# A change to a kernel

A Trainium2 kernel in raw Bass. Each change is traced through the code before it is run; then its result is given, and at the end why.

## The inputs

From the reference program:

~~~python
D_MODEL = 1024
BATCH = 1
SEQ = 128
DEPTH = 2
DEC_BATCH = 1
DEC_SEQ = 512
PAST_LEN = 128
GRID_W = 64
ML_HEADS = 4
ML_HEAD_DIM = 128
ML_WIDTH = ML_HEADS * ML_HEAD_DIM
ML_CHUNK = 64
CV_WIDTH = 512
CV_TAPS = 3
NA_HEADS = 8
NA_HEAD_DIM = 64
NA_WIDTH = NA_HEADS * NA_HEAD_DIM
NA_WIN_ROWS = 8
NA_WIN_COLS = 16
NA_QBLOCK = 16
NA_KBAND = 32
N_BRANCH = 3
N_EXPERTS = 16
EC_CAPACITY_FACTOR = 2
MOE_FF = 1024
ROPE_BASE = 10000.0
NORM_EPS = 1e-6
PROJ_SIZES = (ML_WIDTH, ML_WIDTH, ML_WIDTH, ML_WIDTH, 2 * ML_HEADS, 2 * ML_HEADS,
              CV_WIDTH, CV_WIDTH, CV_WIDTH, NA_WIDTH, NA_WIDTH, NA_WIDTH, N_BRANCH * D_MODEL)
PROJ_WIDTH = sum(PROJ_SIZES)
kernel_name = 'hybrid_mlstm_conv_natten_ec_diffusion_step'
~~~

The reference program's inputs, by name, type and shape:

~~~text
x_prompt: float32 [1, 128, 1024]
x_sample: float32 [1, 512, 1024]
c: float32 [1, 1024]
cache_ctx_k: float32 [1, 2, 128, 8, 64]
cache_ctx_v: float32 [1, 2, 128, 8, 64]
state_mlstm_c: float32 [1, 2, 2, 4, 128, 128]
state_mlstm_n: float32 [1, 2, 2, 4, 128]
state_mlstm_m: float32 [1, 2, 2, 4]
c_ctx: float32 [1024]
ada_w: float32 [2, 1024, 6144]
ada_b: float32 [2, 6144]
norm1_g: float32 [2, 1024]
norm2_g: float32 [2, 1024]
w_in: float32 [2, 1024, 8208]
b_in: float32 [2, 8208]
ml_fbias: float32 [2, 2, 4]
ml_out_g: float32 [2, 512]
cv_w: float32 [2, 3, 512]
na_q_g: float32 [2, 64]
na_k_g: float32 [2, 64]
na_rpb: float32 [2, 8, 15, 31]
w_pa: float32 [2, 512, 1024]
w_pb: float32 [2, 512, 1024]
w_pc: float32 [2, 512, 1024]
w_o: float32 [2, 1024, 1024]
w_router: float32 [2, 1024, 16]
w_gate: float32 [2, 16, 1024, 1024]
w_up: float32 [2, 16, 1024, 1024]
w_down: float32 [2, 16, 1024, 1024]
~~~

## The kernel

This version passes the check below. Parts that the changes do not touch are left out, as marked.

~~~python
import concourse.bass as bass
from concourse import mybir
from contextlib import ExitStack
import numpy as np
F32 = mybir.dt.float32
F32R = mybir.dt.float32r
ALU = mybir.AluOpType
ACT = mybir.ActivationFunctionType
AX = mybir.AxisListType
P = 128
D = 1024
KD = D // P
DEPTH = 2
TP, TS = 128, 512
T = TP + TS
HALF = T // 2
NTILE = T // P
GRID = 64
ROWS = TS // GRID
HM = 4
HN, DN = 8, 64
WB = 512
KB = WB // P
NBLK, QB, KBAND = 4, 16, 32
NE, FF = 16, 1024
CAP_P, CAP_S = 2 * TP // NE, 2 * TS // NE
# ... lines 27 to 41 left out
Q_BV = 98
NPRM = Q_BV + 2 * WB
B_MQ, B_MK, B_MO, B_CB, B_CC, B_CH, B_NQ, B_NK, B_GT = 0, 4, 12, 16, 20, 24, 28, 32, 40
K_ID, K_ONE, K_BLK, K_ROT, K_COS, K_SIN = 0, 128, 256, 384, 512, 1024
K_TRI, K_IOTA, K_SEL = 1536, 1792, 1856
NCONST = 1858
NSLOT = 4
CHUNK = 2048
CC = CHUNK // KD
# ... lines 51 to 56 left out
R_CONV = R_NV + 2
R_MERGE = R_CONV + 6
R_O = R_MERGE + 18
R_EXP = R_O + 4
# ... lines 61 to 63 left out
SPLITS = list(range(R_MQ, R_MERGE)) + [R_MERGE + 3 * (g // 2) + 2 * (g % 2) for g in range(12)] \
    + list(range(R_O, R_O + 4))
MIX_SPLITS = len(SPLITS)
assert MIX_SPLITS % 2 == 0
RING_LAYER = R_EXP + FFN_CHUNKS
assert ADA_FIRST == 2 * NSLOT and FFN_CHUNKS % NW == 0
# ... lines 70 to 72 left out
def ring_slot(l, q):
    return (l * RING_LAYER + q) % NSLOT
def ring_uses(l, q):
    return (l * RING_LAYER + q) // NSLOT
# ... lines 77 to 79 left out
assert ada_of(3 * KD - 1)[-1] == len(ADA_ALL) - 1
class Signal:
    def __init__(self, sem, per_layer, unit=1):
        self.sem, self.per_layer, self.unit = sem, per_layer, unit
    def at(self, l, k):
        return self.sem, (l * self.per_layer + k) * self.unit
def step_program(nc, xT, cond, const, prm, rowp, biasT, ckT, cv, c0, ada_w, w_in, w_pa, w_pb, w_pc,
                 w_o, w_router, w_gate, w_up, w_down, yT, new_k, new_v, new_cn, new_m, nv_dram, x_dram):
    with ExitStack() as ctx:
        def sb(name, shape, dtype=F32):
            return ctx.enter_context(nc.sbuf_tensor(name, shape, dtype))
        def signal(name, per_layer, unit=1):
# ... lines 92 to 97 stand in the diff
        with nc.sbuf_tensor("x", [P, KD, T], F32) as x:
            pass
        h_hi = sb("h_hi", [P, KD, T], F32R)
        with nc.sbuf_tensor("h", [P, KD, T], F32) as h:
            pass
        with nc.sbuf_tensor("w_third", [P, 2, CHUNK], F32R) as w_third:
# ... lines 104 to 110 stand in the diff
        silu_c = sb("silu_c", [P, KD, 32])
        apar = sb("apar", [P, DEPTH, NADA])
        mod = sb("mod", [P, DEPTH, 48, 2])
# ... lines 114 to 125 left out
        ARENA, FF_REST = 21760, 1408
        arena_space = ExitStack()
        arena = arena_space.enter_context(nc.sbuf_tensor("arena", [P, ARENA], F32))
        arena_space.close()
        M_HI = 11520
        with ExitStack() as overlay:
# ... lines 132 to 137 stand in the diff
        xg_lo = sb("xg_lo", [P, KD, 4, CAP], F32R)
        act_hi = sb("act_hi", [P, KD, CAP], F32R)
        act_lo = sb("act_lo", [P, KD, CAP], F32R)
        pick_s = sb("pick_s", [P, NTILE - 1, 4, CAP_S], F32R)
        pick_p = sb("pick_p", [P, 4, 32], F32R)
        scat_s = sb("scat_s", [P, TS], F32R)
# ... lines 144 to 146 left out
        FF_AT = ARENA - FF_REST
        ps = ctx.enter_context(nc.psum_tensor("ps", [P, 8, 512], F32))
        def view(at, *shape, store=arena, size=ARENA):
            n = int(np.prod(shape))
            assert at + n <= size
            a = store[:, at:at + n]
            if len(shape) == 1:
                return a
            names = "abcd"[:len(shape)]
            return a.rearrange("p (%s) -> p %s" % (" ".join(names), " ".join(names)),
                               **{c: s for c, s in zip(names, shape)})
        ident = cst[:, K_ID:K_ID + P]
        ones = cst[:, K_ONE:K_ONE + P]
        blkones = cst[:, K_BLK:K_BLK + P]
        rotate = cst[:, K_ROT:K_ROT + P]
        cosT = cst[:, K_COS:K_COS + TS]
        sinT = cst[:, K_SIN:K_SIN + TS]
        iota = cst[:, K_IOTA:K_IOTA + CAP_S]
        def tri(d):
            return cst[:, K_TRI + d * P:K_TRI + (d + 1) * P]
# ... lines 167 to 170 left out
        select = cst[:, K_SEL:K_SEL + 2]
        ada_slot = view(7040, 2, CHUNK)
        assert 7040 + 2 * CHUNK <= M_HI
        Y_TOP = ARENA - KB * T
        y_ml = view(Y_TOP, KB, T)
        y_na = view(Y_TOP - KB * T, KB, T)
        y_cv = view(Y_TOP - 2 * KB * T, KB, T)
# ... lines 178 to 190 left out
        rope_tmp = view(W_AT + 2560, TS)
        vw = view(W_AT, 8, VX)
        ktok = rstd[:, 0:WB].rearrange("p (a b) -> p a b", a=HM)
        qi = view(W_AT + 4096, 2, TS)
# ... lines 195 to 199 left out
        assert H_AT + HM * NTILE + 8 <= Y_TOP
        h_ml = view(Y_TOP, HM, NTILE, P)
# ... lines 202 to 208 left out
        vband = view(11264, 2, 2, WB)
        probT = view(13312, 2, NKEY)
        att_tok = rstd[:, 0:WB]
        NA_C = 14080
        cks = view(NA_C, KB, P)
        cvs = view(NA_C + 512, WB)
        nvp = view(NA_C + 1024, WB)
        nvst = view(NA_C + 1536, 2, WB)
        assert NA_C + 2560 <= Y_TOP - KB * T
        cc_t = view(0, KB, T)
# ... lines 219 to 224 stand in the diff
        def ff(at, *shape):
            return view(at, *shape, store=arena_rest, size=FF_REST)
        scat_p = ff(0, TP)
# ... lines 228 to 241 left out
        slot_landed = [semaphore(f"slot{s}_landed") for s in range(NSLOT)]
        slot_used = [semaphore(f"slot{s}_used") for s in range(NSLOT)]
# ... lines 244 to 266 left out
        unit_full = signal("unit_full", 1)
# ... lines 268 to 305 left out
        yml_ready = signal("yml_ready", KB)
# ... lines 307 to 319 left out
        att_ps = signal("att_ps", 5)
        att_scaled = signal("att_scaled", 5)
        out_turned = signal("out_turned", 5)
# ... lines 323 to 329 stand in the diff
        tok_copied = signal("tok_copied", 10)
        logit_ps = signal("logit_ps", 1)
        logit_shift = signal("logit_shift", 1)
# ... lines 333 to 368 left out
        pool_passed = semaphore("pool_passed")
# ... lines 370 to 386 left out
        U_GATE, U_ADA, U_Y = [], {}, []
        for i in range(3 * KD):
# ... lines 389 to 391 left out
            U_Y.append(unit("dve", 1))
# ... lines 393 to 402 left out
        unit_full.per_layer = full_before[-1]
        act_emptied.per_layer = act_before[-1]
        dve_emptied.per_layer = dve_before[-1]
        def bank(u):
            return 2 * (u % 4)
        def filled(l, u):
            return unit_full.at(l, full_before[u] + 1)
# ... lines 410 to 428 left out
        def triple(c):
            return c // 3, slice(c % 3 * VX, c % 3 * VX + VX)
# ... lines 431 to 433 left out
        def ff_slot(l, g):
            return ring_slot(l, R_EXP + g)
        def ff_landed(l, g):
            return slot_landed[ff_slot(l, g)], (ring_uses(l, R_EXP + g) + 3) * 16
        def ff_lo_ready(l, g):
            return slot_used[ff_slot(l, g)], ring_uses(l, R_EXP + g) + 1
# ... lines 440 to 451 left out
        def _(sp):
            def load(l, q, src):
                s = ring_slot(l, q)
                if l == 0 and q < NSLOT:
                    sp.wait_ge(ada_ps, ADA_FIRST - NSLOT + q + 1)
                else:
                    sp.wait_ge(slot_used[s], ring_uses(l, q))
                n = src.shape[2]
                dst = ring[:, s, 0:src.shape[1] * n].rearrange("p (k n) -> p k n", n=n)
                sp.dma_start(dst, src).then_inc(slot_landed[s], 16)
            def rows_of(w, c, n=CC):
                return w.rearrange("(k p) n -> p k n", p=P)[:, :, c:c + n]
            sp.dma_start(cond_in[:, :, :], cond.rearrange("(k p) c -> p k c", p=P)).then_inc(cond_loaded, 16)
            for n in range(ADA_FIRST):
                if n >= NSLOT:
                    sp.wait_ge(ada_ps, n - NSLOT + 1)
                sp.dma_start(ring[:, n % NSLOT, :].rearrange("p (k n) -> p k n", n=CC),
                             rows_of(ada_w[0, :, :], CC * n)).then_inc(slot_landed[n % NSLOT], 16)
            for l in range(DEPTH):
# ... lines 471 to 479 left out
                for j in range(2):
                    for b, c in enumerate((C_CC, C_CH, C_CB)):
                        load(l, R_CONV + 3 * j + b, rows_of(win_l, c + CC * j))
                for b, w in enumerate((w_pa, w_pb, w_pc)):
                    for j in range(2):
                        first = R_MERGE + 6 * b + 3 * j
# ... lines 486 to 488 left out
                for j in range(4):
                    load(l, R_O + j, rows_of(w_o[l, :, :], CC * j))
                for e in range(NE):
                    for c, (w, kh, nh) in enumerate(expert_chunks):
# ... lines 493 to 495 left out
        def _(pool):
            def split(l, q0, count=2):
                first = SPLITS.index(q0)
                for si in range(first, first + count):
                    q, b = SPLITS[si], si % 2
                    s = ring_slot(l, q)
                    n = KD * GC if R_G <= q < R_G + 2 else CHUNK
                    pool.wait_ge(slot_landed[s], (ring_uses(l, q) + 3) * 16)
                    pool.wait_ge(hi_used[b], l * (MIX_SPLITS // 2) + si // 2 + 1)
                    pool.wait_ge(lo_used[b], l * (MIX_SPLITS // 2) + si // 2 + 1)
                    pool.sem_inc(pool_passed, 1)
                    pool.tensor_copy(w_hi[:, b, 0:n], ring[:, s, 0:n]).then_inc(hi_ready, 1)
# ... lines 508 to 513 stand in the diff
                if l:
                    pool.dma_start(x_dram, x[:, :, :]).then_inc(x_saved.sem, 16)
                pool.dma_start(par[:, :], prm[l, :, NADA:]).then_inc(params_in.sem, 16)
                pool.dma_start(rowpar[:, :], rowp[l, :, :]).then_inc(params_in.sem, 16)
# ... lines 518 to 523 stand in the diff
                split(l, R_MV)
                pool.wait_ge(*rows_ready.at(l, 1))
                pool.sem_inc(pool_passed, 1)
# ... lines 527 to 530 left out
                pool.sem_inc(pool_passed, 1)
                pool.dma_start(new_cn[l, :, :, :].rearrange("g d v -> d g v"), cout).then_inc(state_out.sem, 16)
                pool.wait_ge(*nd_ready.at(l, 2 * HM))
                pool.sem_inc(pool_passed, 1)
# ... lines 535 to 539 left out
                for t in range(NTILE):
                    pool.wait_ge(*nv_staged.at(l, t + 1))
                    pool.sem_inc(pool_passed, 1)
                    if t == 0:
                        pool.wait_ge(*head_normed.at(l, 8))
                        pool.sem_inc(pool_passed, 1)
# ... lines 546 to 553 left out
                pool.sem_inc(pool_passed, 1)
# ... lines 555 to 562 left out
                for n in (2, 3):
                    pool.wait_ge(*att_ps.at(l, n))
                    pool.sem_inc(pool_passed, 1)
                    band_load(n)
                split(l, R_CONV + 2, SPLITS.index(R_O) + 2 - SPLITS.index(R_CONV + 2))
                pool.wait_ge(*filled(l, U_WO - 1))
                if l:
                    pool.wait_ge(*x_saved.at(l - 1, 1))
                pool.sem_inc(pool_passed, 1)
                pool.dma_start(x[:, :, :], x_dram if l else xT.rearrange("(k p) t -> p k t", p=P))\
                    .then_inc(x_back.sem, 16)
                split(l, R_O + 2)
                for t in range(NTILE):
                    pool.wait_ge(*tok_copied.at(l, 2 * t + 2))
                    pool.tensor_tensor(tok_lo[:, t, :], h_tok[:, t, :], tok_hi[:, t, :].bitcast(F32),
                                       ALU.subtract).then_inc(tok_low.sem, 1)
# ... lines 579 to 581 left out
            pool.wait_ge(stored, 16)
            pool.wait_ge(*state_out.at(DEPTH - 1, 3))
            pool.wait_ge(*nv_stored[0].at(DEPTH - 1, 3))
# ... lines 585 to 600 stand in the diff
                    for k in range(nk):
                        last = pe.matmul(ps[:, bank(u) + half, 0:HALF], weights(k),
                                         acts(k)[:, half * HALF:(half + 1) * HALF],
                                         start=(k == 0), stop=(k == nk - 1))
                return last.then_inc(unit_full.sem, 1)
            def split_chunk(l, q, n=CC):
                si = SPLITS.index(q)
                s = ring_slot(l, q)
                pe.wait_ge(hi_ready, l * MIX_SPLITS + si + 1)
                pe.wait_ge(slot_used[s], ring_uses(l, q) + 1)
                return (si % 2,) + tuple(w[:, si % 2, 0:KD * n].rearrange("p (k n) -> p k n", n=n)
                                         for w in (w_hi, w_lo))
            def leave(b):
                pe.drain()
                pe.sem_inc(hi_used[b], 1)
                pe.sem_inc(lo_used[b], 1)
            def split_unit(l, u, hi, lo, f0, fresh=False, acts=(h_hi, h_lo)):
                free_unit(l, u)
                for half in range(2):
                    at = slice(half * HALF, (half + 1) * HALF)
                    for k in range(KD):
                        if fresh and half == 0:
                            pe.wait_ge(*h_split.at(l, k + 1))
                        for part, (w, a) in enumerate(((hi, acts[0]), (hi, acts[1]), (lo, acts[0]))):
                            last = pe.matmul(ps[:, bank(u) + half, 0:HALF], w[:, k, f0:f0 + P], a[:, k, at],
                                             start=(k == 0 and part == 0), stop=(k == KD - 1 and part == 2))
                return last.then_inc(unit_full.sem, 1)
# ... lines 628 to 633 left out
            def release(s):
                pe.drain()
                pe.sem_inc(slot_used[s], 1)
            def project_tokens(l, q, u0):
                two = {}
                for t, j in [(t, 0) for t in range(4)] + [(t, 1) for t in range(4)] + [(4, 0), (4, 1)]:
                    if j == 0:
                        free_unit(l, u0 + t)
# ... lines 642 to 644 left out
                    at = slice(t * P, (t + 1) * P)
                    for k in range(KD):
                        for part, (a, w) in enumerate(((h_hi, hi), (h_lo, hi), (h_hi, lo))):
                            last = pe.matmul(ps[:, bank(u0 + t), j * CC:(j + 1) * CC], a[:, k, at], w[:, k, :],
                                             start=(k == 0 and part == 0), stop=(k == KD - 1 and part == 2))
                    if j == 1:
                        last.then_inc(unit_full.sem, 1)
                for b, _, _ in two.values():
                    leave(b)
            def rope_rows(l, u0, src, first):
                for i in range(HM):
                    free_unit(l, u0 + i)
                    pe.wait_ge(*emptied(l, u0 - HM + i))
                    pe.matmul(ps[:, bank(u0 + i), :], rotate, src[:, i, TP:T], start=True, stop=True)\
                        .then_inc(unit_full.sem, 1)
            def head_sums(l, u0, n0, lhs, tmp):
                for i in range(KB):
                    pe.wait_ge(*sq_ready.at(l, n0 + i + 1))
                    tile_unit(l, u0 + i, lambda k: lhs, lambda k: tmp[:, i, :], 1)
            def turn_heads(l):
                for hd in range(HM):
                    pe.wait_ge(*h_scaled.at(l, hd + 1))
                    free_unit(l, U_TURN + hd)
                    b = bank(U_TURN + hd)
                    for t in range(NTILE):
                        last = pe.transpose(ps[:, b + t // 4, t % 4 * P:(t % 4 + 1) * P], h_ml[:, hd, t, :], ident)
                    last.then_inc(unit_full.sem, 1)
# ... lines 672 to 691 left out
            def ada_first():
                for n in range(ADA_FIRST):
                    s = n % NSLOT
                    pe.wait_ge(slot_landed[s], (n // NSLOT + 1) * 16)
# ... lines 696 to 790 left out
            def attention(l):
# ... lines 792 to 810 left out
                def turn(s, a):
                    if a >= 2:
                        pe.wait_ge(*act_turned.at(l, 2 * s + a - 1))
                    elif s:
                        pe.wait_ge(*dve_turned.at(l, 2 * (s - 1) + a + 1))
                        if a == 0 and s >= 3:
                            pe.wait_ge(*att_copied.at(l, (s - 1) // 2))
# ... lines 818 to 867 left out
                        turn_out(s // 2 - 1)
                turn_out(4)
            def convolution(l):
# ... lines 871 to 883 stand in the diff
                            for f in range(2):
                                dt = 4 * j + 2 * g + f
                                i = b * KD + dt
                                split_unit(l, U_GATE[i], hi, lo, f * P)
                                ada = ada_of(i) if l == 0 else ()
# ... lines 889 to 901 stand in the diff
                pe.wait_ge(*merged_ready.at(l, 24))
                for j in range(4):
                    b, hi, lo = split_chunk(l, R_O + j)
# ... lines 905 to 907 left out
            def route(l):
# ... lines 909 to 926 left out
                pe.sem_inc(pe_passed, 1)
# ... lines 928 to 931 left out
            def gather(l, quad, dt):
# ... lines 933 to 940 left out
                at = slice(dt * P, (dt + 1) * P)
                for t in range(1, NTILE):
                    for part, tok in enumerate((tok_hi, tok_lo)):
                        pe.matmul(out[:, :, 0:CAP_S], tok[:, t, at], pick_s[:, t - 1, :, :],
                                  start=(t == 1 and part == 0), stop=(t == NTILE - 1 and part == 1))
                for part, tok in enumerate((tok_hi, tok_lo)):
                    last = pe.matmul(out[:, :, CAP_S:CAP], tok[:, 0, at], pick_p[:, :, 0:CAP_P],
                                     start=(part == 0), stop=(part == 1))
# ... lines 949 to 1048 left out
            for b in range(2):
                pe.sem_inc(hi_used[b], 1)
                pe.sem_inc(lo_used[b], 1)
            pe.wait_ge(cond_ready, 1)
            pe.wait_ge(const_loaded, 16)
            for l in range(DEPTH):
# ... lines 1055 to 1070 left out
                pe.sem_inc(pe_passed, 1)
# ... lines 1072 to 1093 left out
                pe.wait_ge(*att_copied.at(l, 5))
# ... lines 1095 to 1114 left out
        def _(act):
            def gathered_hi(l, quad, dt):
                act.wait_ge(*gather_ps.at(l, KD * quad + dt + 1))
                act.activation(xg_hi[:, dt, :, :].rearrange("p e c -> p (e c)"),
                               ps[:, GATHER_BANK[dt], 0:4 * CAP], ACT.Copy).then_inc(xg_hi_ready.sem, 1)
# ... lines 1120 to 1126 left out
            def expert(l, e):
                quad, i = e // 4, e % 4
                for c in range(EXP_CHUNKS):
# ... lines 1130 to 1135 left out
                    act.activation(w_his[g % NW], ring[:, ff_slot(l, g), :], ACT.Copy).then_inc(ff_hi_ready.sem, 1)
# ... lines 1137 to 1143 left out
                    if c in (7, 10):
                        half = (c - 7) // 3
                        act.wait_ge(*actT_ps.at(l, 2 * e + half + 1))
                        act.activation(act_hi[:, 4 * half:4 * half + 4, :].rearrange("p f c -> p (f c)"),
                                       ps[:, 7, 0:4 * CAP], ACT.Copy).then_inc(actT_hi.sem, 1)
                    if c == 11 and i < 3:
                        act.wait_ge(*scat_ps.at(l, 3 * quad + i + 1))
                        if i == 1:
                            act.activation(scat_p, ps[:, 2, 0:TP], ACT.Copy).then_inc(scat_ready.sem, 1)
                        else:
                            act.activation(scat_s[:, :], ps[:, 2, :], ACT.Copy).then_inc(scat_ready.sem, 1)
# ... lines 1155 to 1181 left out
            def empty(l, u, out, bias, func=ACT.Identity, scale=1.0):
                act.wait_ge(*filled(l, u))
                return act.activation(cols(out), pair_ps(u), func, bias=bias, scale=scale)\
                    .then_inc(act_emptied.sem, 1)
            def empty_queries(l, u, out, bias):
                act.wait_ge(*filled(l, u))
# ... lines 1188 to 1198 left out
            def head_roots(l, u0, tmp, scale):
                for i in range(KB):
                    empty(l, u0 + i, tmp[:, i, :], eps[:, :], ACT.Sqrt, scale)
                    act.drain()
                    act.sem_inc(root_ready.sem, 1)
            def mlstm(l):
# ... lines 1205 to 1216 left out
                def copy_triples(out, banks):
                    flat = out.rearrange("p a b -> p (a b)")
                    for b, n in zip(banks, (3, 3, 2)):
                        at = 3 * VX * banks.index(b)
                        last = act.activation(flat[:, at:at + n * VX], ps[:, b, 0:n * VX], ACT.Copy)
                    return last
                def exponentials(s):
# ... lines 1224 to 1227 left out
                    act.activation(qi[:, s % 2, :], ps[:, 4 + d, :], ACT.Exp,
                                   bias=par[:, Q_M0 + d * HM + hd:Q_M0 + d * HM + hd + 1]).then_inc(qe_ready.sem, 1)
# ... lines 1230 to 1238 left out
                def copy_nums(s):
# ... lines 1240 to 1243 left out
                    act.activation(nums[hd % 2][:, 4 * d:4 * d + 4, :].rearrange("p (a b) c -> p a (b c)", a=2),
                                   ps[:, 6:8, 0:2 * VX], ACT.Copy).then_inc(num_copied.sem, 1)
                def squares(hd):
# ... lines 1247 to 1253 left out
                    for n, (i, t) in enumerate(tiles):
# ... lines 1255 to 1273 left out
            def attention(l):
# ... lines 1275 to 1283 left out
                def copy(s, a):
                    w = TP if asteps[s][0] is None else NKEY
                    act.wait_ge(*turned.at(l, 4 * s + a + 1))
                    act.activation(probT[:, a, 0:w], ps[:, 4 + a, 0:w], ACT.Copy).then_inc(act_turned.sem, 1)
                act.wait_ge(*head_normed.at(l, 8))
                act.wait_ge(*yml_ready.at(l, KB))
                bias_load(0)
                bias_load(1)
                for s in range(10):
# ... lines 1293 to 1295 left out
                    exp(s, 0)
                    exp(s, 1)
                    exp(s, 2)
# ... lines 1299 to 1304 stand in the diff
                act.dma_start(ada_slot[:, a % 2, :].rearrange("p (k n) -> p k n", n=CC),
                              ada_w[l, :, :].rearrange("(k p) n -> p k n", p=P)[:, :, CC * c:CC * (c + 1)])\
                    .then_inc(ada_landed[a % 2], 16)
            def ada_copy(n):
# ... lines 1309 to 1311 left out
                act.activation(mod_row(n), ps[:, ada_bank(n), 0:CC], ACT.Copy).then_inc(ada_copied, 1)
            act.dma_start(x[:, :, :], xT.rearrange("(k p) t -> p k t", p=P)).then_inc(x_loaded, 16)
            act.dma_start(cst[:, :], const).then_inc(const_loaded, 16)
# ... lines 1315 to 1318 left out
            for l in range(DEPTH):
# ... lines 1320 to 1341 left out
                act.activation(acol[:, :, :, :].rearrange("p a b c -> p (a b c)"), ps[:, 0, 0:80], ACT.Copy)
# ... lines 1343 to 1364 left out
                for i in range(KB):
                    empty(l, u_conv(i, 0), cc_t[:, i, :], bcol(B_CC + i))
                if l == 0:
# ... lines 1368 to 1374 stand in the diff
                    for n in ada_of(i) if l == 0 else ():
                        ada_copy(n)
                        if n + 2 < len(ADA_ALL):
# ... lines 1378 to 1384 left out
                for n in range(2 * NTILE):
                    t, half = n // 2, n % 2
                    act.wait_ge(*tok_ps.at(l, n + 1))
                    act.activation(tok_hi[:, t, half * 512:(half + 1) * 512], ps[:, 4 + n % 4, :], ACT.Copy)
                    act.activation(h_tok[:, t, half * 512:(half + 1) * 512], ps[:, 4 + n % 4, :], ACT.Copy)
                    act.drain()
                    act.sem_inc(tok_copied.sem, 1)
# ... lines 1392 to 1399 left out
        def _(dve):
# ... lines 1401 to 1406 left out
            def rope(l, u0, dst):
                for i in range(HM):
                    dve.wait_ge(*filled(l, u0 + i))
                    dve.tensor_tensor(rope_tmp, ps[:, bank(u0 + i), :], sinT, ALU.mult).then_inc(dve_emptied.sem, 1)
# ... lines 1411 to 1414 left out
            def gate_rows(l):
# ... lines 1416 to 1418 left out
                dve.wait_ge(*filled(l, U_G))
                dve.tensor_scalar(cols(row_ig[0:8, :]), ps[0:8, bank(U_G):bank(U_G) + 2, 0:HALF], rowpar[:, 0:1],
                                  None, ALU.add).then_inc(dve_emptied.sem, 1)
                b = bank(U_G + 1)
                dve.wait_ge(*filled(l, U_G + 1))
                dve.tensor_scalar(cols(row_lf[0:8, :]), ps[0:8, b:b + 2, 0:HALF], rbias[:, :], None, ALU.add)\
# ... lines 1425 to 1429 left out
                dve.scalar_tensor_tensor(row_lf[0:8, :], row_lf[0:8, :], 0.0, row_t[0:8, :], ALU.min, ALU.subtract)
                dve.drain()
                for d in range(2):
                    for g, (lo, hi) in enumerate(SEG):
                        order = slice(lo, hi) if d == 0 else (slice(hi - 1, lo - 1 if lo else None, -1))
# ... lines 1435 to 1439 left out
                for d in range(2):
                    dve.tensor_tensor(rowA[0:8, d, :], row_ig[0:8, :], rowB[0:8, d, :], ALU.subtract)
                dve.drain()
                for d in range(2):
                    last = dve.tensor_tensor(rowB[0:8, d, :], rowB[0:8, d, :], rowM[0:8, d, :], ALU.subtract)
# ... lines 1445 to 1538 left out
            def heads_out(l):
                for hd in range(HM):
                    u = U_TURN + hd
                    dve.wait_ge(*emptied(l, U_MO + hd))
                    dve.wait_ge(*filled(l, u))
                    for b, lo, hi in ((0, 0, 512), (1, 512, T)):
                        last = dve.scalar_tensor_tensor(y_ml[:, hd, lo:hi], ps[:, bank(u) + b, 0:hi - lo],
                                                        par[:, Q_OG + hd:Q_OG + hd + 1], sig_mo[:, hd, lo:hi],
# ... lines 1547 to 1549 left out
                    dve.sem_inc(yml_ready.sem, 1)
# ... lines 1551 to 1557 left out
            def add_row_bias(l, u, out, at):
                dve.wait_ge(*filled(l, u))
                return dve.tensor_tensor(out, ps[:, bank(u), :], par[:, Q_BV + at:Q_BV + at + WB], ALU.add)
            def attention(l):
                def maxima(s):
# ... lines 1563 to 1568 left out
                    for a in range(4):
                        dve.wait_ge(*score_ps.at(l, 4 * s + a + 1))
                        dve.sem_inc(dve_passed, 1)
# ... lines 1572 to 1592 left out
                def copy_out(nb):
                    dve.wait_ge(*out_turned.at(l, nb + 1))
                    src = ps[:, 4, :].rearrange("p (j q) -> p j q", j=KB)
                    if nb == 0:
                        last = dve.tensor_copy(y_na[:, :, 0:TP], src)
                    else:
                        n = nb - 1
                        for j in range(KB):
                            last = dve.tensor_copy(
                                y_na[:, j, TP:T].rearrange("p (r c) -> p r c", c=GRID)[:, :, n * QB:(n + 1) * QB],
                                src[:, j, :].rearrange("p (r c) -> p r c", c=QB))
                    last.then_inc(att_copied.sem, 1)
                maxima(0)
                for s in range(10):
# ... lines 1607 to 1610 left out
                    copy(s, 2)
                    copy(s, 3)
                    if s % 2 == 0 and s:
# ... lines 1614 to 1619 stand in the diff
                    dve.memset(u_pad[:, lo:lo + 1], 0.0)
                dve.memset(u_pad[:, TP + 1:TP + 2], 0.0)
                dve.memset(u_pad[:, T + 3:T + 4], 0.0)
                for j in range(2):
                    for f in range(2):
# ... lines 1625 to 1628 left out
                        dve.wait_ge(*filled(l, u))
                        dve.scalar_tensor_tensor(cols(ct), pair_ps(u), par[:, Q_BIN + B_CH + i:Q_BIN + B_CH + i + 1],
# ... lines 1631 to 1635 left out
                        for tap_at in range(3):
                            tap = par[:, Q_CW + 4 * tap_at + i:Q_CW + 4 * tap_at + i + 1]
# ... lines 1638 to 1645 left out
                    for f in range(2):
                        i = 2 * j + f
                        u = u_conv(i, 2)
                        dve.wait_ge(*filled(l, u))
                        dve.scalar_tensor_tensor(cols(y_cv[:, i, :]), pair_ps(u),
                                                 par[:, Q_BIN + B_CB + i:Q_BIN + B_CB + i + 1],
                                                 cols(conv_t[:, f, :]), ALU.add, ALU.mult)\
                            .then_inc(dve_emptied.sem, 1)
                    dve.drain()
                    dve.sem_inc(conv_done.sem, 2)
            def merge(l):
# ... lines 1657 to 1662 stand in the diff
                    dve.wait_ge(*filled(l, U_Y[i]))
                    out = merged[:, dt, :] if i < KD else prod_t
                    dve.tensor_tensor(cols(out), pair_ps(U_Y[i]), cols(gate_t[:, i % 2, :]), ALU.mult)\
# ... lines 1666 to 1670 left out
                    if i >= 2 * KD:
                        dve.tensor_copy(merged_hi[:, dt, :], merged[:, dt, :])
                        dve.drain()
                        dve.tensor_tensor(merged_lo[:, dt, :], merged[:, dt, :], merged_hi[:, dt, :].bitcast(F32),
                                          ALU.subtract)
                        dve.drain()
                    dve.sem_inc(merged_ready.sem, 1)
# ... lines 1678 to 1682 left out
            def mix_in(l):
                dve.wait_ge(*x_back.at(l, 1))
                for k in range(KD):
                    u = U_WO + k
                    b = bank(u)
                    dve.wait_ge(*filled(l, u))
                    for g, half, lo, hi in ((0, 0, 0, TP), (1, 0, TP, HALF), (1, 1, 0, HALF)):
                        t = half * HALF
# ... lines 1691 to 1695 left out
                dve.sem_inc(x_mixed.sem, KD)
            def route(l):
# ... lines 1698 to 1701 left out
                dve.tensor_tensor(aff[:, :, :], lg, smax[:, :, None].to_broadcast([P, NTILE, NE]), ALU.subtract)\
# ... lines 1703 to 1747 left out
            def gathered_lo(l, quad, dt):
                dve.wait_ge(*xg_hi_ready.at(l, KD * quad + dt + 1))
                dve.tensor_tensor(xg_lo[:, dt, :, :].rearrange("p e c -> p (e c)"),
                                  ps[:, GATHER_BANK[dt], 0:4 * CAP],
                                  xg_hi[:, dt, :, :].rearrange("p e c -> p (e c)").bitcast(F32),
                                  ALU.subtract).then_inc(xg_ready.sem, 1)
            def output_lows(l, e, half):
                rows, at = slice(64 * (e % 2), 64 * (e % 2) + CAP_S), slice(half * 512, (half + 1) * 512)
                dve.wait_ge(*y_hi_ready.at(l, 2 * e + half + 1))
                dve.tensor_tensor(y_lo[rows, at], ps[0:CAP_S, half, :], y_hi[rows, at].bitcast(F32),
                                  ALU.subtract).then_inc(y_lo_ready.sem, 1)
# ... lines 1759 to 1769 left out
            def expert(l, e):
                quad, i = e // 4, e % 4
                for c in range(EXP_CHUNKS):
# ... lines 1773 to 1777 left out
                    dve.tensor_tensor(w_los[g % NW], ring[:, s, :], w_his[g % NW].bitcast(F32),
                                      ALU.subtract).then_inc(slot_used[s], 1)
# ... lines 1780 to 1799 left out
                    if c in (7, 10):
                        half = (c - 7) // 3
                        dve.wait_ge(*actT_hi.at(l, 2 * e + half + 1))
                        at = slice(4 * half, 4 * half + 4)
                        dve.tensor_tensor(act_lo[:, at, :].rearrange("p f c -> p (f c)"), ps[:, 7, 0:4 * CAP],
                                          act_hi[:, at, :].rearrange("p f c -> p (f c)").bitcast(F32),
                                          ALU.subtract).then_inc(actT_ready.sem, 1)
# ... lines 1807 to 1830 left out
            for l in range(DEPTH):
# ... lines 1832 to 1840 left out
                dve.tensor_scalar(gq[:, :], par[:, Q_GQ:Q_GQ + 1], DN ** -0.5, None, ALU.mult)
                dve.drain()
                for k in range(KD):
# ... lines 1844 to 1849 stand in the diff
                for t in range(NTILE):
                    dve.wait_ge(*filled(l, U_MV + t))
                    dve.tensor_tensor(mvx[:, t, :, 0:P],
                                      ps[:, bank(U_MV + t), :].rearrange("p (h v) -> p h v", h=HM),
                                      par[:, Q_BV:Q_BV + WB].rearrange("p (h v) -> p h v", h=HM), ALU.add)\
                        .then_inc(dve_emptied.sem, 1)
                dve.memset(mvx[:, :, :, P:VX], 1.0)
                dve.tensor_copy(c0x[:, :, P], par[:, Q_N0:Q_N0 + 8])
# ... lines 1858 to 1861 left out
                for t in range(NTILE):
                    if t in (0, 2):
                        norm_heads(l, KB, nk, ml_tmp, lambda i: par[:, Q_GK:Q_GK + 1],
# ... lines 1865 to 1868 left out
                    add_row_bias(l, U_NV + t, out, WB).then_inc(dve_emptied.sem, 1)
                    dve.drain()
                    dve.sem_inc(nv_staged.sem, 1)
                for b in range(2):
                    dve.memset(bias_t[:, b, :, WINK:NKEY], 0.0)
# ... lines 1874 to 1879 stand in the diff
                route(l)
                picks(l, 0)
                for dt in range(KD):
# ... lines 1883 to 1891 left out
                dve.sem_inc(layer_x.sem, 1)
def constants():
    k = np.zeros((P, NCONST), np.float32)
# ... lines 1895 to 1898 left out
    half = 32
    freqs = (np.float32(10000.0) ** (-np.arange(half, dtype=np.float32) / np.float32(half))).astype(np.float32)
    t = np.arange(TS)
    for b, pos in enumerate(((t // GRID).astype(np.float32), (t % GRID).astype(np.float32))):
        ang = freqs[:, None] * pos[None, :]
        for s in range(2):
            at = 64 * b + 32 * s
            k[at:at + 32, K_COS:K_COS + TS] = np.cos(ang)
            k[at:at + 32, K_SIN:K_SIN + TS] = np.sin(ang)
# ... lines 1908 to 1916 left out
def kernel(**inputs):
# ... lines 1918 to 1932 left out
    prm = np.concatenate([
# ... lines 1934 to 1937 left out
        np.broadcast_to(b_in[:, None, C_MV:C_MV + WB], (DEPTH, P, WB)),
        np.broadcast_to(b_in[:, None, C_NV:C_NV + WB], (DEPTH, P, WB))], axis=2)
# ... lines 1940 to 1949 left out
    arrays = {
        "xT": xT, "cond": cond, "const": constants(), "prm": prm, "rowp": rowp, "biasT": biasT,
        "ckT": a["cache_ctx_k"][0].reshape(DEPTH, P, WB).transpose(0, 2, 1),
        "cv": a["cache_ctx_v"][0].reshape(DEPTH, P, WB),
# ... lines 1954 to 1976 left out
~~~

## The check

Each version is built for the chip and then run in the instruction-level simulator with its race detector on. The run must end, and the outputs must be finite and agree with the reference within bounds. A version can fail by a data race, a semaphore race, a deadlock, NaN or inf, wrong values, a read of memory that it has not written, or a refusal by the build. The simulator fills memory that was never written with NaN and refuses most reads of bytes that still belong to an earlier tile. The race detector takes semaphore waits and drains, with what follows from them, as order. Queue order serves between TensorE's matmuls and transposes, except in the row-tile case below; on another engine it does not order a compute instruction's write after an earlier compute instruction's read, whatever the distance. It also counts as data races, when nothing orders them, two engines on one PSUM bank and 32-partition quadrant, reads included; two matmuls from different row tiles of one tiling mode into one bank and quadrant; and two Pool instructions in which different Q7 cores both read or both write the same 16 partitions, the cores being counted from each operand's start partition. A wait on an engine's compute instruction covers its earlier compute instructions. Most reads of SBUF or PSUM bytes last written under another tensor's name are refused, padding included.

## Change 1, to the kernel above

~~~diff
--- before.py
+++ after.py
@@ -92,6 +92,8 @@
             return Signal(ctx.enter_context(nc.semaphore(name)), per_layer, unit)
         def semaphore(name):
             return ctx.enter_context(nc.semaphore(name))
+        with nc.sbuf_tensor("ring_r", [P, NSLOT, CHUNK], F32R) as ring_r:
+            pass
         ring = sb("ring", [P, NSLOT, CHUNK])
         w_hi = sb("w_hi", [P, 2, CHUNK], F32R)
         w_lo = sb("w_lo", [P, 2, CHUNK], F32R)
@@ -104,7 +106,11 @@
             with nc.sbuf_tensor("act_row", [P, 2, 512], F32) as act_row:
                 pass
         h_lo = sb("h_lo", [P, KD, T], F32R)
+        with nc.sbuf_tensor("cst_r", [P, NCONST], F32R) as cst_r:
+            pass
         cst = sb("cst", [P, NCONST])
+        with nc.sbuf_tensor("par_r", [P, NPRM], F32R) as par_r:
+            pass
         par = sb("par", [P, NPRM])
         rowpar = sb("rowpar", [8, 4])
         cond_in = sb("cond_in", [P, KD, 2])
@@ -132,6 +138,8 @@
             merged_lo = overlay.enter_context(nc.sbuf_tensor("merged_lo", [P, KD, T], F32R))
             overlay.enter_context(nc.sbuf_tensor("overlay_gap", [P, M_HI - KD * T], F32))
             merged_hi = overlay.enter_context(nc.sbuf_tensor("merged_hi", [P, KD, T], F32R))
+        with nc.sbuf_tensor("arena_r", [P, ARENA], F32R) as arena_r:
+            pass
         tok_hi = sb("tok_hi", [P, NTILE, D], F32R)
         tok_lo = sb("tok_lo", [P, NTILE, D], F32R)
         xg_hi = sb("xg_hi", [P, KD, 4, CAP], F32R)
@@ -219,6 +227,14 @@
         u_pad = view(2560, T + 4)
         conv_t = view(2560 + T + 4, 2, T)
         merged = view(0, KD, T)
+        branch_y = (y_ml, y_cv, y_na)
+        branch_hi = tuple(view(at, KB, T, store=arena_r) for at in (M_HI, Y_TOP, Y_TOP))
+        branch_lo = tuple(view(at, KB, T, store=arena_r) for at in (Y_TOP, Y_TOP - 2 * KB * T, Y_TOP - KB * T))
+        assert M_HI + KB * T <= Y_TOP - 2 * KB * T
+        wp_hi = tuple(a.rearrange("p (k n) -> p k n", k=2)
+                      for a in (par_r[:, Q_BV:Q_BV + 2 * WB], cst_r[:, K_COS:K_COS + 2 * WB]))
+        wp_hi_f = tuple(a.rearrange("p (k n) -> p k n", k=2)
+                        for a in (par[:, Q_BV:Q_BV + 2 * WB], cst[:, K_COS:K_COS + 2 * WB]))
         prod_t = view(5120, T)
         gate_t = view(5120 + T, 2, T)
         assert 5120 + 3 * T <= 7040 and M_HI + KD * T <= Y_TOP - KB * T
@@ -323,7 +339,11 @@
         att_copied = signal("att_copied", 5)
         cc_ready = signal("cc_ready", KB)
         conv_done = signal("conv_done", KB)
-        gate_ready = signal("gate_ready", 24)
+        branch_hi_ready = signal("branch_hi_ready", 3 * KB)
+        branch_ready = signal("branch_ready", 3 * KB)
+        wp_ready = signal("wp_ready", 6)
+        wp_used = signal("wp_used", 6)
+        cos_back = signal("cos_back", 1, 16)
         merged_ready = signal("merged_ready", 24)
         x_mixed = signal("x_mixed", KD)
         tok_ps = signal("tok_ps", 10)
@@ -508,6 +528,23 @@
                     pool.drain()
                     pool.tensor_tensor(w_lo[:, b, 0:n], ring[:, s, 0:n], w_hi[:, b, 0:n].bitcast(F32),
                                        ALU.subtract).then_inc(slot_used[s], 1)
+                    if R_MERGE <= q < R_O and (q - R_MERGE) % 3 == 0:
+                        split_branch(l, (q - R_MERGE) // 3)
+            def split_branch(l, n):
+                q = R_MERGE + 3 * n + 1
+                s = ring_slot(l, q)
+                pool.wait_ge(slot_landed[s], (ring_uses(l, q) + 3) * 16)
+                if n or l:
+                    pool.wait_ge(*wp_used.at(l, n))
+                pool.sem_inc(pool_passed, 1)
+                w, w_r = (a[:, s, :].rearrange("p (k n) -> p k n", k=KB) for a in (ring, ring_r))
+                for i in range(2):
+                    pool.tensor_copy(wp_hi[i], w[:, 2 * i:2 * i + 2, :])
+                pool.drain()
+                for i in range(2):
+                    last = pool.tensor_tensor(w_r[:, 2 * i:2 * i + 2, :], w[:, 2 * i:2 * i + 2, :], wp_hi_f[i],
+                                              ALU.subtract)
+                last.then_inc(wp_ready.sem, 1)
             for l in range(DEPTH):
                 pool.dma_start(apar[:, l, :], prm[l, :, 0:NADA]).then_inc(apar_loaded, 16)
             for l in range(DEPTH):
@@ -518,6 +555,8 @@
                 pool.dma_start(wr[:, :, :], w_router[l, :, :].rearrange("(k p) e -> p k e", p=P))\
                     .then_inc(params_in.sem, 16)
                 pool.dma_start(c0x[:, :, 0:P], c0[l, :, :, :].rearrange("g d v -> d g v")).then_inc(params_in.sem, 16)
+                if l:
+                    pool.dma_start(cst[:, K_COS:K_COS + 2 * TS], const[:, K_COS:K_COS + 2 * TS]).then_inc(cos_back.sem, 16)
                 split(l, R_MQ)
                 split(l, R_G)
                 split(l, R_MK)
@@ -585,16 +624,28 @@
             pool.wait_ge(*newk_out.at(DEPTH - 1, 1))
         @block.tensor
         def _(pe):
-            def chunk(l, q, n):
-                s = ring_slot(l, q)
-                pe.wait_ge(slot_landed[s], (ring_uses(l, q) + 3) * 16)
-                return s, ring[:, s, :].rearrange("p (k n) -> p k n", n=n)
             def free_unit(l, u):
                 v = u - 4
                 while l and v >= 0 and units[v] == "ada":
                     v -= 4
                 if v >= 0:
                     pe.wait_ge(*emptied(l, v))
+            def branch_unit(l, b, i):
+                u = U_Y[i]
+                free_unit(l, u)
+                f = slice(i % 4 * P, (i % 4 + 1) * P)
+                q = R_MERGE + 3 * (2 * b + i % KD // 4) + 1
+                w_lows = ring_r[:, ring_slot(l, q), :].rearrange("p (k n) -> p k n", k=KB)
+                for half in range(2):
+                    at = slice(half * HALF, (half + 1) * HALF)
+                    for k in range(KB):
+                        if i % KD == 0 and half == 0:
+                            pe.wait_ge(*branch_ready.at(l, KB * b + k + 1))
+                        highs, lows = wp_hi[k // 2][:, k % 2, f], w_lows[:, k, f]
+                        for part, (w, y) in enumerate(((highs, branch_hi[b]), (highs, branch_lo[b]), (lows, branch_hi[b]))):
+                            last = pe.matmul(ps[:, bank(u) + half, 0:HALF], w, y[:, k, at],
+                                             start=(k == 0 and part == 0), stop=(k == KB - 1 and part == 2))
+                last.then_inc(unit_full.sem, 1)
             def tile_unit(l, u, weights, acts, nk):
                 free_unit(l, u)
                 for half in range(2):
@@ -871,13 +922,7 @@
                 for j in range(2):
                     project(l, R_CONV + 3 * j, [U_CV + 6 * j + v for v in range(6)])
             def merge(l):
-                for b, y in enumerate((y_ml, y_cv, y_na)):
-                    if b == 0:
-                        pe.wait_ge(*yml_ready.at(l, KB))
-                    if b == 1:
-                        pe.wait_ge(*conv_done.at(l, KB))
-                    if b == 2:
-                        pe.wait_ge(*att_copied.at(l, 5))
+                for b in range(3):
                     for j in range(2):
                         for g in range(2):
                             half, hi, lo = split_chunk(l, R_MERGE + 6 * b + 3 * j + 2 * g)
@@ -889,13 +934,13 @@
                                 for n in ada[:1]:
                                     ada_later(n)
                                 if dt % 4 == 0:
-                                    sp, wp = chunk(l, R_MERGE + 6 * b + 3 * j + 1, 512)
-                                tile_unit(l, U_Y[i], lambda k: wp[:, k, dt % 4 * P:(dt % 4 + 1) * P],
-                                          lambda k: y[:, k, :], KB)
+                                    pe.wait_ge(*wp_ready.at(l, 2 * b + j + 1))
+                                branch_unit(l, b, i)
                                 for n in ada[1:]:
                                     ada_later(n)
                             leave(half)
-                        release(sp)
+                        release(ring_slot(l, R_MERGE + 6 * b + 3 * j + 1))
+                        pe.sem_inc(wp_used.sem, 1)
                 if l == 0:
                     ada_turn(len(ADA_ALL) - 1)
             def mix_out(l):
@@ -1299,6 +1344,15 @@
                     copy(s, 0)
                     exp(s, 3)
                     copy(s, 1)
+            def branch_highs(l, b):
+                if b == 0:
+                    act.wait_ge(*att_copied.at(l, 5))
+                if b == 1:
+                    act.wait_ge(*conv_done.at(l, KB))
+                if b:
+                    act.wait_ge(*filled(l, U_Y[KD * b - 1]))
+                for k in range(KB):
+                    act.activation(branch_hi[b][:, k, :], branch_y[b][:, k, :], ACT.Copy).then_inc(branch_hi_ready.sem, 1)
             def ada_load(n):
                 l, c = ADA_ALL[n]
                 a = n - ADA_FIRST
@@ -1368,7 +1422,10 @@
                     act.wait_ge(*att_copied.at(l, 5))
                     for n in range(ADA_FIRST, ADA_FIRST + 2):
                         ada_load(n)
+                branch_highs(l, 0)
                 for i in range(3 * KD):
+                    if i in (KD, 2 * KD):
+                        branch_highs(l, i // KD)
                     if i >= 2:
                         act.wait_ge(*merged_ready.at(l, i - 1))
                     empty(l, U_GATE[i], gate_t[:, i % 2, :], bcol(B_GT + i), ACT.Sigmoid)
@@ -1614,6 +1671,11 @@
                         copy_out(s // 2 - 1)
                 scale(4)
                 copy_out(4)
+            def branch_lows(l, b):
+                for k in range(KB):
+                    dve.wait_ge(*branch_hi_ready.at(l, KB * b + k + 1))
+                    dve.tensor_tensor(branch_lo[b][:, k, :], branch_y[b][:, k, :], branch_hi[b][:, k, :].bitcast(F32),
+                                      ALU.subtract).then_inc(branch_ready.sem, 1)
             def convolution(l):
                 dve.wait_ge(*newk_out.at(l, 1))
                 for lo in (0, TP + 2):
@@ -1657,6 +1719,8 @@
                 for i in range(3 * KD):
                     dt = i % KD
                     ada = ada_of(i) if l == 0 else ()
+                    if i in (KD, 2 * KD):
+                        branch_lows(l, i // KD)
                     if ada and i:
                         mod_add(ada[0] - 1)
                     dve.wait_ge(*emptied(l, U_GATE[i]))
@@ -1844,6 +1908,8 @@
                     dve.wait_ge(*h_ready.at(l, k + 1))
                     dve.tensor_tensor(h_lo[:, k, :], h[:, k, :], h_hi[:, k, :].bitcast(F32), ALU.subtract)\
                         .then_inc(h_split.sem, 1)
+                if l:
+                    dve.wait_ge(*cos_back.at(l - 1, 1))
                 rope(l, U_RQ, mq)
                 gate_rows(l)
                 rope(l, U_RK, mk)
@@ -1874,6 +1940,7 @@
                 dve.drain()
                 attention(l)
                 convolution(l)
+                branch_lows(l, 0)
                 merge(l)
                 mix_in(l)
                 root_x(l, 1)
~~~

### Trace

1. Hunks in order.
- `ring_r`, `cst_r`, `par_r`, `arena_r`: F32R tensors opened and closed at once; the first three stand before `ring`, `cst`, `par`, the last before `tok_hi`.
- `branch_hi`, `branch_lo`: views of `arena_r`. `wp_hi`, `wp_hi_f`: views of `par_r`/`cst_r` and `par`/`cst`.
- Signals: `gate_ready` goes; `branch_hi_ready`, `branch_ready`, `wp_ready`, `wp_used`, `cos_back` come.
- Pool: `split_branch` after gate chunks; cos/sin reload for `l` = 1.
- PE: `chunk` goes; `branch_unit` comes; `merge` loses three waits, gains `wp_ready` and `wp_used`.
- ACT: `branch_highs`, called at 0, 8, 16.
- DVE: `branch_lows`, a `cos_back` wait, a call after `convolution`.

2. Aliases. A closed tensor returns its bytes to the next allocation, as `merged_hi` over `arena` shows. So `ring_r`, `cst_r`, `par_r` lie on `ring`, `cst`, `par`. `arena_r` opens after `arena_space.close()` and after the overlay, at the arena's base. Lines 126 to 131 show nothing live between, so the space does not grow.

3. Offsets, in floats. `KB * T` = 2560, `Y_TOP` = 21760 − 2560 = 19200. `y_ml` 19200, `y_na` 16640, `y_cv` 14080. `branch_hi` = 11520, 19200, 19200. `branch_lo` = 19200, 14080, 16640, each in place on its source. The assert: 11520 + 2560 = 14080 ≤ 14080 holds. `wp_hi[0]` is `par_r[:, 98:1122]`, the bias rows at `Q_BV`; `wp_hi[1]` is `cst_r[:, 512:1536]`, cos and sin.

4. Names on read. The check refuses most reads of bytes last written under another tensor's name. Is there such a read? In `split_branch`:
`pool.tensor_copy(wp_hi[i], w[:, 2 * i:2 * i + 2, :])` writes under `par_r` and `cst_r`.
`pool.tensor_tensor(w_r[...], w[...], wp_hi_f[i], ALU.subtract)` reads `wp_hi_f[0]` = `par[:, Q_BV:Q_BV + 2 * WB]`, which is the tensor `par`.
The same bytes were last written under `par_r`, two instructions earlier, with only `pool.drain()` between. The existing split avoids this by reading `w_hi[:, b, 0:n].bitcast(F32)`, which keeps the writer's name. `wp_hi_f` is a slice of the other tensor, not a bitcast. The read is refused on every schedule, at `l` = 0, `n` = 0, `i` = 0; `i` = 1 repeats it with `cst` after `cst_r`.

5. Other reads by name. `branch_lows` reads `branch_y[b]` under `arena`, written under `arena`, and `branch_hi[b]...bitcast(F32)` under `arena_r`, written by ACT under `arena_r`. PE reads `w_lows` under `ring_r` after Pool wrote `w_r`. Layer 1 rewrites `par[:, :]` and `cst[:, 512:1536]` by DMA before the bias and `rope` reads. These names match.

6. Is step 4 reached, or does something come earlier? `SPLITS` for the merge is `R_MERGE + 3 * (g // 2) + 2 * (g % 2)`: offsets 0, 2, 3, 5, 6, 8, up to 17. `split_branch` fires at offsets 0, 3, …, 15, so `n` = 0..5 and `q` = `R_MERGE` + 1, 4, …, 16. For `l` = 0, `n` = 0 the only wait is `slot_landed[s]` for chunk `R_MERGE + 1`. That load needs chunk `R_MERGE − 3` = `R_CONV + 3` split, which Pool has done earlier in its own stream. Nothing blocks the path.

7. What orders the first `tensor_copy` into `par_r` and `cst_r` after the old readers? DVE reads `par[:, Q_BV + at:...]` in `add_row_bias`, then `dve.drain()` and `sem_inc(nv_staged)`; Pool waits `nv_staged.at(l, t + 1)` for every `t`. The drain covers DVE's earlier compute instructions, and the two `rope` calls and the `mvx` bias stand earlier on DVE. So the write comes after those reads.

8. `branch_highs(l, 0)` writes 11520..14080, over `vband` (11264..13312) and `probT` (13312 onward). It waits `att_copied.at(l, 5)`, which follows `out_turned` number 5, the last PE work of attention. `y_ml` is covered by `act.wait_ge(*yml_ready.at(l, KB))` in ACT's `attention`. `branch_lows(l, 0)` overwrites `y_ml[:, k]` after `branch_hi_ready` k + 1, carried by the ACT copy that read it. This path depends on no Pool merge step and can run before step 4; the printed lines order each access.

9. Counts. `wp_ready`: 6 per layer; PE waits `2 * b + j + 1` = 1..6 at `dt` = 0 and 4. `wp_used`: one per (`b`, `j`), after `release`, which drains PE. Pool waits `at(0, 1)` = 1 at `n` = 1, `at(0, 5)` = 5 at the last, `at(1, 0)` = 6. Does `n` = 1 close a cycle? Pool order is chunk +0, branch 0, +2, +3, branch 1. Chunk +3 needs `leave` of buffer used by +0, given after `g` = 0; branch 1 needs the release after `g` = 1, which needs only +2. No cycle forms. `branch_ready` and `branch_hi_ready` count 12 per layer, waits 1..4, 5..8, 9..12.

10. Later branches. `branch_highs(l, 1)` writes 19200, which PE read as `branch_lo[0]`; it waits `filled(l, U_Y[7])`, the last such matmul. For `b` = 2 it waits `U_Y[15]`; `y_na` rests on the earlier `att_copied` wait. DVE's read of `branch_hi[1]` precedes `branch_ready` 8, which PE waited on. `merged_hi` (11520..16640) is written from `i` = 16, after DVE waits `filled(U_Y[16])`, later than all PE reads of `branch_hi[0]` and `branch_lo[1]`.

11. Removed waits: `yml_ready`, `conv_done`, `att_copied`, `slot_landed` on PE. The first three now arrive through `branch_ready` for the `U_Y` units, the last through `wp_ready`. The gate unit before them relies on `free_unit` and on `pe.wait_ge(*att_copied.at(l, 5))` in the layer loop. Any remaining use of `gate_ready` or `chunk` would be in lines left out.

12. Layer 1. The cos reload needs PE's reads of `cst_r` finished; Pool has waited `filled(l, U_WO - 1)` and `tok_copied` in layer 0. `cos_back.at(0, 1)` = 16 meets the single DMA. This lies after step 4 in any case.

13. Operand legality. Pool touches SBUF only. Matmul operands are all F32R, [128, 128] by [128, 320], within one bank. Offsets are whole 4-byte elements. The in-place subtracts overlap exactly, element on element.

14. Weighing. Counts agree, no cycle appears, and the new writes are ordered by printed waits. The one fault is certain on every schedule: the first `pool.tensor_tensor` of `split_branch(0, 0)` reads `par` where `par_r` wrote last. The run is expected to stop there with a refused read of another tensor's bytes.

Verdict before the run: it reads memory that it has not written, or goes out of bounds (chance of passing: 10 in 100).

### Result

The version read memory that it had not written, or went out of bounds.

~~~text
RuntimeError: Attempt to read data for sbuf tensor par (id: 19) accessed memory that's potentially conflicting with
  - par_r (line 112, 
~~~

## Trying a fix

Step 4 found this fault. The refused `par` (id 19) is `wp_hi_f[0]`, and `par_r` (line 112, where the message is cut) is its last writer. A repair must read `wp_hi` under its own name; deriving both views by bitcast also mends the `cst` pair.

~~~diff
--- before.py
+++ after.py
@@ -234,6 +234,5 @@
         wp_hi = tuple(a.rearrange("p (k n) -> p k n", k=2)
                       for a in (par_r[:, Q_BV:Q_BV + 2 * WB], cst_r[:, K_COS:K_COS + 2 * WB]))
-        wp_hi_f = tuple(a.rearrange("p (k n) -> p k n", k=2)
-                        for a in (par[:, Q_BV:Q_BV + 2 * WB], cst[:, K_COS:K_COS + 2 * WB]))
+        wp_hi_f = tuple(a.bitcast(F32) for a in wp_hi)
         prod_t = view(5120, T)
         gate_t = view(5120 + T, 2, T)
~~~

Both subtractions in `split_branch` now read bytes under `par_r` and `cst_r`, the names that wrote them, after the same `pool.drain()`. The views keep their shape and place, so no count or space total moves. The risk is what the early stop hid: the merge, the in-place splits in `arena_r` and the layer 1 reload run for the first time. Steps 8 to 12 order these by printed waits, though some rest on left-out lines, so a pass is likely. Chance of passing: 80 in 100.

The patched version passed the check.

The run confirms that the bitcast views of `wp_hi` pass, `cst` pair included; nothing ran on a chip. The patch only quiets the check: addresses, values and order stay as before, and nothing of the change is given up. The forecast says that "the in-place splits in `arena_r`" "run for the first time". That is not shown for branch 0, whose split can precede the refused read, as step 8 says. No other hunk was tested alone.

## Why change 1 failed

The deciding rule is the check's own: most reads of bytes last written under another tensor's name are refused, this `pool.tensor_tensor` read among them, even where the addresses agree. Before the change no printed line wrote the bias or cos and sin columns under a second name, so plain slices of `par` and `cst` were safe to read.

By the code, only the checker objects: both versions read the same bytes with the same ordering, so this fault would not change what a chip computes (not run on a chip).

The trace in hindsight. Step 4 decided it. One detail of step 4 is false: between the write to `par_r` and the refused read stands the `i` = 1 copy into `cst_r` as well as `pool.drain()`, which does not change its conclusion. Step 2's alias of `par_r` on `par` is confirmed by the message. Step 11 left open whether `gate_ready` or `chunk` was still used in left-out lines; the build and the patched version settle that no such use breaks it. The patched version keeps the waits of steps 7 to 12 unchanged and passed, so the check found no race or deadlock there.

To carry over. When a change aliases one tensor over another and writes through the alias, check each later read of those bytes for the writer's name. A `.bitcast(F32)` of the written view keeps the name; most reads through a slice of the other tensor are refused until that name rewrites the bytes.
